# A change to a kernel

A Trainium2 kernel in raw Bass. Each change is traced through the code before it is run; then its result is given, and at the end why.

## The inputs

From the reference program:

~~~python
D_MODEL = 1024
BATCH = 1
SEQ = 256
DEPTH = 2
GRID_W = 64
CTX_LEN = 256
EPS = 1e-6
CONV_DIM = 512
CONV_WIDTH = 31
MLSTM_HEADS = 4
MLSTM_QK = 64
MLSTM_V = 128
MLSTM_CHUNK = 64
AB_SIZES = (CONV_DIM, CONV_DIM, MLSTM_HEADS * MLSTM_QK, MLSTM_HEADS * MLSTM_QK,
            MLSTM_HEADS * MLSTM_V, MLSTM_HEADS * MLSTM_V, 4 * MLSTM_HEADS)
AB_IN = sum(AB_SIZES)
AB_OUT = CONV_DIM + MLSTM_HEADS * MLSTM_V
MLA_HEADS = 16
MLA_Q_LORA = 512
MLA_KV_LORA = 256
MLA_NOPE = 64
MLA_ROPE = 32
MLA_V = 64
MLA_QK = MLA_NOPE + MLA_ROPE
MLA_IN = MLA_Q_LORA + MLA_KV_LORA + MLA_ROPE
ROPE_BASE = 10000.0
ATTN_BLOCK = 128
FFN_DIM = 2816
FFN_CONV_WIDTH = 3
HEAD_DIM = 64
ROPE_THETA = 10000.0
SWA_HEADS = 16
SWA_KV_HEADS = 4
SWA_WINDOW = 128
SWA_BLOCK = 128
SWA_Q = SWA_HEADS * HEAD_DIM
SWA_KV = SWA_KV_HEADS * HEAD_DIM
SWA_IN = SWA_Q + 2 * SWA_KV
NSA_HEADS = 16
NSA_KV_HEADS = 4
CMP_LEN = 32
CMP_STRIDE = 16
CMP_HIDDEN = 256
SEL_BLOCK = 64
SEL_TOPN = 16
NSA_WINDOW = 512
def setup_inputs(seed=0):
    out = dict(first_inputs(seed))
    for name, value in second_inputs(seed + 1).items():
        if name != "x":
            out[name + "_2"] = value
    return out
def setup_inputs(seed=0):
    import zlib
    import numpy as np
    out = dict(_drawn_inputs(seed))
    spreads = {}
    factors = {'ab_conv_b': 6.993,
     'ab_ln_b': 8.0,
     'ab_head_gain': 3.324,
     'mla_q_norm': 7.595,
     'mla_kv_norm': 4.507,
     'mla_q_gain': 8.0,
     'mla_k_gain': 8.0,
     'ffn_conv_b': 6.928,
     'a_sinks_2': 22.32,
     'b_cmp_pos_k_2': 8.0,
     'b_cmp_pos_v_2': 3.825,
     'b_cmp_k_w1_2': 4.328,
     'b_cmp_k_w2_2': 3.83}
    for name, (base, spread) in spreads.items():
        noise = np.random.default_rng([zlib.crc32(name.encode()), seed]).standard_normal(out[name].shape)
        drawn = base * np.exp(spread * noise) if base else spread * noise
        out[name] = jnp.asarray(drawn.astype(out[name].dtype))
    for name, factor in factors.items():
        out[name] = (out[name] * factor).astype(out[name].dtype)
    return out
~~~

## The kernel

This version passes the check below. Parts that the changes do not touch are left out, as marked.

~~~python
import math
import numpy as np
import concourse.bass as bass
from concourse import mybir
from concourse.alu_op_type import AluOpType as ALU
F32 = mybir.dt.float32
F32R = mybir.dt.float32r
BF16 = mybir.dt.bfloat16
U32 = mybir.dt.uint32
ACT = mybir.ActivationFunctionType
AX = mybir.AxisListType
P = 128
D = 1024
KD = D // P
T = 256
# ... lines 16 to 30 left out
ADA_CHUNKS = 6 * D // 512
EXTRA = (2 * T - 1) // (P + 1)
# ... lines 33 to 39 left out
UNIT = KD * P
# ... lines 41 to 43 left out
DQ = D // DUNIT
# ... lines 45 to 54 left out
BASE = {}
# ... lines 56 to 78 left out
def program(nc, stream, table, x_in, out, upto=None):
# ... lines 80 to 96 left out
    ps = nc.alloc_psum_tensor("ps", [P, 8, 512], F32)
# ... lines 98 to 111 left out
    masks_ready, slot_read, out_stored = sem("masks_ready"), sem("slot_read"), sem("out_stored")
# ... lines 113 to 143 left out
    def slots_read(eng, stage, n):
        eng.wait_ge(slot_read, BASE[stage] + n)
# ... lines 146 to 148 left out
    parts = nc.alloc_sbuf_tensor("parts", [P, PARTS], F32R)
    class Cut:
        def __init__(self, name, stage, W, nu):
# ... lines 152 to 154 left out
            self.x_lead = parts[:, 0:at].rearrange("p (k t) -> p k t", k=KD)
            self.x_rest = parts[:, at:2 * at].rearrange("p (k t) -> p k t", k=KD)
            w = parts[:, 2 * at:2 * at + 2 * nb * UNIT].rearrange("p (a b k c) -> p a b k c", a=2, b=nb, k=KD)
            self.w_lead, self.w_rest = w[:, 0], w[:, 1]
            self.G = Signals("cut", name + "_cut", x_lead=KD, x_rest=KD, lead=nu, rest=nu // 2, product=nu)
        def lead(self, act, g):
            if g >= self.nu:
                return
            n = BASE[self.stage] + g // UPS
            act.eng.wait_ge(weights_ready[n % NS], 16 * (n // NS + 1))
            if g >= self.buffers:
                self.G.wait(act.eng, "product", g - self.buffers + 1)
            nc.scalar.activation(self.w_lead[:, g % self.buffers], units(ring[:, n % NS, :])[:, g % UPS], ACT.Copy)\
              .then_inc(self.G["lead"], 1)
        def rest(self, dve, g):
            if g >= self.nu:
                return
            n = BASE[self.stage] + g // UPS
            self.G.wait(dve.eng, "lead", g + 1)
            nc.vector.tensor_tensor(self.w_rest[:, g % self.buffers], units(ring[:, n % NS, :])[:, g % UPS],
                                    self.w_lead[:, g % self.buffers].bitcast(F32), ALU.subtract)\
              .then_inc(slot_read if g % UPS == UPS - 1 else self.G["rest"], 1)
        def input_lead(self, act, k, src):
            nc.scalar.activation(self.x_lead[:, k, :], src, ACT.Copy).then_inc(self.G["x_lead"], 1)
        def input_rest(self, dve, k, src):
            self.G.wait(dve.eng, "x_lead", k + 1)
            nc.vector.tensor_tensor(self.x_rest[:, k, :], src, self.x_lead[:, k, :].bitcast(F32), ALU.subtract)\
              .then_inc(self.G["x_rest"], 1)
        def unit(self, pe, g, dst, t0=0):
            if g % UPS == UPS - 1:
                slots_read(pe.eng, self.stage, g // UPS + 1)
            else:
                assert pe.slots.n == BASE[self.stage] + g // UPS
                pe.slots.n += 1
                self.G.wait(pe.eng, "rest", g // UPS + 1)
            wl, wr = self.w_lead[:, g % self.buffers], self.w_rest[:, g % self.buffers]
            for k in range(KD):
                if g == 0:
                    self.G.wait(pe.eng, "x_rest", k + 1)
                xl, xr = self.x_lead[:, k, t0:], self.x_rest[:, k, t0:]
# ... lines 195 to 220 left out
    def ada_products(pe, layer, first, count):
        if first == 0:
# ... lines 223 to 225 left out
        for s in range(first, first + count):
# ... lines 227 to 234 left out
            mm.then_inc(slot_read, 1)
    def ada_turns(pe, layer, first, count):
        for chunk in range(first, first + count):
# ... lines 238 to 246 left out
    def ada_rows_out(eng, copy, layer, first, count):
        for chunk in range(first, first + count):
# ... lines 249 to 311 left out
    def mixer0():
# ... lines 313 to 338 left out
        def tensor(pe):
# ... lines 340 to 348 left out
            mm.then_inc(slot_read, 1)
            for s, banks in enumerate([(5, 6), (0, 1)]):
# ... lines 351 to 357 left out
                mm.then_inc(slot_read, 1)
            eng.wait_ge(sem("conv_in_ready"), 4)
            eng.wait_ge(sem("m_qk_ready"), 2)
            for s in range(2):
# ... lines 362 to 366 left out
                mm.then_inc(slot_read, 1)
# ... lines 368 to 370 left out
            for s, banks in enumerate([(0, 1), (4, 2)]):
# ... lines 372 to 376 left out
                mm.then_inc(slot_read, 1)
# ... lines 378 to 427 left out
        def scalar(act):
            eng = act.eng
            C.lead(act, 0)
# ... lines 431 to 433 left out
            C.lead(act, 1)
            for b in range(4):
                for c in range(2):
                    C.lead(act, 2 * b + C.buffers + c)
# ... lines 438 to 448 left out
            for n, bank in enumerate((5, 6, 0, 1)):
                slots_read(eng, "ab", 6 + n // 2)
                nc.scalar.activation(qk[:, n, :], ps[:, bank, :], ACT.Copy,
                                     scale=(1.0 if n < 2 else QK_M ** -0.5)).then_inc(sem("m_qk_ready"), 1)
            slots_read(eng, "ab", 9)
            for t, bank in enumerate((2, 3, 5, 6)):
                nc.scalar.activation(v1[:, t, :, 0:V_M], ps[:, bank, :].rearrange("p (h v) -> p h v", h=HEADS_M),
                                     ACT.Copy).then_inc(sem("m_v_ready"), 1)
# ... lines 457 to 460 left out
            nc.scalar.activation(gcol[:, :, :], ps[:, 3, :].rearrange("p (t r) -> p t r", t=4), ACT.Copy)\
# ... lines 462 to 466 left out
            for i in range(2 * HEADS_M):
# ... lines 468 to 480 left out
                ada_rows_out(eng, lambda o, v: nc.scalar.activation(o, v, ACT.Copy), 1,
# ... lines 482 to 500 left out
        def vector(dve):
            eng = dve.eng
            eng.wait_ge(sem("m_borders_ready"), 1)
            C.rest(dve, 0)
            for k in range(KD):
                C.input_rest(dve, k, h[:, k, :])
            C.rest(dve, 1)
            for b in range(4):
                for c in range(2):
                    C.rest(dve, 2 * b + C.buffers + c)
# ... lines 511 to 518 left out
            dve.add(nc.vector.tensor_tensor(mx, mx, lfs, ALU.subtract))
# ... lines 520 to 532 left out
            for r in (f, g):
                dve.add(nc.vector.tensor_tensor(rows[r, :], gi[r, :], cum[r, :], ALU.subtract))
# ... lines 535 to 543 left out
            nc.vector.scalar_tensor_tensor(rows[32:36, :], cum[f, :], -1.0, mx[f, :], ALU.mult, ALU.subtract)
            nc.vector.scalar_tensor_tensor(rows[96:100, :], cum[g, :], -1.0, mx[g, :], ALU.mult, ALU.subtract)\
# ... lines 546 to 608 left out
            for b in range(4):
                nc.vector.tensor_tensor(u[:, b, :], u[:, b, :], ps[:, 7, :], ALU.subtract)\
# ... lines 611 to 628 left out
    def out_proj(name, plan, c0, ready, layer=None, gate=None, src=None):
# ... lines 630 to 636 left out
        def scalar(act):
            for g in range(2):
                C.lead(act, g)
# ... lines 640 to 642 left out
            for g in range(2, KD):
                C.lead(act, g)
        def vector(dve):
            for g in range(2):
                C.rest(dve, g)
            for k in range(KD):
                C.input_rest(dve, k, src[:, k, c0:NTOK])
            for g in range(2, C.buffers):
                C.rest(dve, g)
            for m in range(KD):
                C.rest(dve, m + C.buffers)
# ... lines 654 to 667 left out
    def ffn(name, nblk, c0, conv, layer, gate, src_ready, src):
# ... lines 669 to 679 left out
        def tensor(pe):
# ... lines 681 to 687 left out
            for q in range(DQ):
                if q >= 2:
                    R.wait(pe.eng, "x", 2 * (q - 1))
                for f in range(nblk):
# ... lines 692 to 697 left out
                    if n % DPS == DPS - 1:
                        mm.then_inc(slot_read, 1)
        def scalar(act):
            C.lead(act, 0)
# ... lines 702 to 704 left out
            for g in range(1, C.buffers):
                C.lead(act, g)
            for f in range(nblk):
                for c in range(2):
                    C.lead(act, 2 * f + C.buffers + c)
# ... lines 710 to 719 left out
        def vector(dve):
            C.rest(dve, 0)
            for k in range(KD):
                C.input_rest(dve, k, src[:, k, c0:NTOK])
            for g in range(1, C.buffers):
                C.rest(dve, g)
            for f in range(nblk):
                for c in range(2):
                    C.rest(dve, 2 * f + C.buffers + c)
# ... lines 729 to 749 left out
    def attention(name, n_it, scores, segments, factors, values, exp_scale, before):
# ... lines 751 to 787 left out
        def scalar(act):
            for step in range(n_it + 2):
# ... lines 790 to 805 left out
                if step >= 2:
                    it = step - 2
                    head, i = it // TT, it % TT
                    if head % 2 == 1 and i == TT - 1:
                        G.wait(act.eng, "out", it + 1)
                        nc.scalar.activation(h[:, head // 2, T:NTOK], ps[:, 6 + (head // 2) % 2, 0:T], ACT.Copy)\
# ... lines 812 to 870 left out
    def mla_proj():
# ... lines 872 to 892 left out
        S = lambda s: sem(f"mla_{s}")
        def tensor(pe):
            eng = pe.eng
            for s in range(2):
# ... lines 897 to 903 left out
                mm.then_inc(slot_read, 1)
# ... lines 905 to 909 left out
            mm.then_inc(slot_read, 1)
# ... lines 911 to 927 left out
            for n in range(3):
# ... lines 929 to 933 left out
                mm.then_inc(slot_read, 1)
            w0 = pe.slots.take().rearrange("p (n k c) -> p n k c", n=2, k=2)
            w1 = pe.slots.take().rearrange("p (n k c) -> p n k c", n=2, k=2)
            for n in range(len(tiles)):
                if n + 1 < len(tiles) and tiles[n + 1][0] == "k":
# ... lines 939 to 944 left out
                    for c in range(4):
# ... lines 946 to 951 left out
                        else:
                            mm.then_inc(slot_read, 1)
# ... lines 954 to 961 left out
        def scalar(act):
# ... lines 963 to 969 left out
            nc.scalar.activation(kr[:, :, :], ps[:, 6, 0:4 * ROPE].rearrange("p (t c) -> p t c", t=4), ACT.Copy)\
# ... lines 971 to 975 left out
            for n in range(3):
                slots_read(eng, "mla_uq", n + 1)
                for t in range(2):
                    nc.scalar.activation(q_raw[:, t, n * 512:(n + 1) * 512], ps[:, 2 * n + t, :], ACT.Copy)\
                      .then_inc(S("q_raw"), 1)
            def fill(n):
# ... lines 982 to 985 left out
                if kind == "q":
                    eng.wait_ge(S("q_raw"), 6)
                    nc.scalar.activation(tile.rearrange("p h c -> p (h c)"), q_raw[:, t, :], ACT.Copy)\
                      .then_inc(S("tile"), 1)
                else:
                    for c in range(4):
                        ukv_chunk_done(eng, t, c)
                        nc.scalar.activation(tile[:, 4 * c:4 * c + 4, 0:NOPE],
                                             ps[:, c, :].rearrange("p (h c) -> p h c", h=4)[:, :, 0:NOPE], ACT.Copy)\
                          .then_inc(S("k_taken"), 1)
                    nc.scalar.activation(tile[:, :, NOPE:QK_MLA], kr[:, t:t + 1, :].to_broadcast([P, H_MLA, ROPE]),
                                         ACT.Copy).then_inc(S("tile"), 1)
# ... lines 998 to 1021 left out
        def turned_out(eng, unit, n, c):
# ... lines 1023 to 1026 left out
            if unit is nc.scalar:
                if 4 * n + c:
                    eng.wait_ge(S("turned"), 4 * n + c)
                nc.scalar.activation(dst, src, ACT.Copy).then_inc(S("turned"), 1)
# ... lines 1031 to 1033 left out
        def vector(dve):
# ... lines 1035 to 1051 left out
            for n, (kind, t) in enumerate(tiles):
# ... lines 1053 to 1074 left out
                else:
# ... lines 1076 to 1085 left out
                    nc.vector.tensor_tensor(r1, tm[:, 0], tm[:, 1], ALU.subtract)
# ... lines 1087 to 1102 left out
    def layer_norm(name, after, which):
# ... lines 1104 to 1116 left out
        def vector(dve):
            after(dve.eng, KD)
            G.wait(dve.eng, "mean", 1)
            for k in range(KD):
                nc.vector.tensor_tensor(cen[:, k, :], x[:, k, T:NTOK], ps[:, 0, 0:T], ALU.subtract)\
# ... lines 1122 to 1141 left out
    def swa():
# ... lines 1143 to 1150 left out
        S = lambda s: sem(f"swa_{s}")
# ... lines 1152 to 1155 left out
        def tensor(pe):
# ... lines 1157 to 1166 left out
            mm.then_inc(slot_read, 1)
            rotate_tensor(pe, name, jobs, lambda n: pe.eng.wait_ge(S("copied"), 10), (4, 5, 6, 7))
        def scalar(act):
            C.lead(act, 0)
# ... lines 1171 to 1173 left out
            for g in range(1, C.buffers):
                C.lead(act, g)
            for b in range(10):
                C.lead(act, b + C.buffers)
                C.done(act.eng, b + 1)
                dst = q[:, b, :] if b < 8 else k[:, b - 8, :]
                nc.scalar.activation(dst, ps[:, b % 8, 0:T], ACT.Copy).then_inc(S("copied"), 1)
            slots_read(act.eng, "swa_in", 6)
            for t in range(TT):
                nc.scalar.activation(v[:, t, :], ps[:, 2 + t, 0:T], ACT.Copy).then_inc(S("v"), 1)
        def vector(dve):
            C.rest(dve, 0)
            for k in range(KD):
                C.input_rest(dve, k, x[:, k, T:NTOK])
            for g in range(1, 10):
                C.rest(dve, g)
# ... lines 1190 to 1240 left out
    def nsa():
# ... lines 1242 to 1258 left out
        S = lambda s: sem(f"nsa_{s}")
# ... lines 1260 to 1273 left out
        def tensor(pe):
# ... lines 1275 to 1280 left out
            for s in range(2):
# ... lines 1282 to 1286 left out
                mm.then_inc(slot_read, 1)
# ... lines 1288 to 1295 left out
            for n in range(2):
# ... lines 1297 to 1299 left out
                for m in range(2):
# ... lines 1301 to 1304 left out
                    mm.then_inc(slot_read, 1)
# ... lines 1306 to 1319 left out
        def scalar(act):
            eng = act.eng
            C.lead(act, 0)
# ... lines 1323 to 1325 left out
            for g in range(1, C.buffers):
                C.lead(act, g)
            for b in range(16):
                C.lead(act, b + C.buffers)
                C.done(eng, b + 1)
                dst = q[:, b, :] if b < 8 else kvs[:, (b - 8) // 2, b % 2, :]
                nc.scalar.activation(dst, ps[:, b % 8, 0:T], ACT.Copy).then_inc(S("copied"), 1)
            slots_read(eng, "nsa_in", 10)
            for t in range(TT):
                nc.scalar.activation(v[:, t, :, :], ps[:, t, :].rearrange("p (n c) -> p n c", n=2), ACT.Copy)\
# ... lines 1336 to 1344 left out
            nc.scalar.activation(kcc, ps[:, 3, 0:NB], ACT.Copy).then_inc(S("kcc"), 1)
            eng.wait_ge(S("vcc_done"), 1)
            nc.scalar.activation(vcc[0:NCMP, :, :], ps[0:NCMP, 2, 0:KV2 * HD].rearrange("p (g c) -> p g c", g=KV2),
                                 ACT.Copy).then_inc(S("vcc"), 1)
        def vector(dve):
            eng = dve.eng
            C.rest(dve, 0)
            for k in range(KD):
                C.input_rest(dve, k, x[:, k, T:NTOK])
            for g in range(1, 16):
                C.rest(dve, g)
# ... lines 1356 to 1399 left out
        att = attention("nsa", H2 * TT, scores, segments, factors, values, HD ** -0.5,
                        before)
        return dict(name=name, tensor=tensor, scalar=scalar, vector=vector), att
    def moe():
        NR = NEXP + EXTRA
        NU, ND = F2, F2 * D // SLOT
        NSL = NU + ND
        GRP = 4
        NG = NU // GRP
        FAR = 1e6
        x_tok, hid, t1, hT, S_, Sg, GT, y, lg, mx8, ix8, pick, gate, RK, GV, sel, part, sm = carve(
            TT * D, F2 * P, 2 * GRP * P, 2 * GRP * P, TT * P, TT * P, T, D, TT * NEXP, TT * NEXP, TT * NEXP,
            2 * TT * NEXP, TT * NEXP, TT * (NR + 1), TT * (NR + 1), EXTRA * NEXP, EXTRA * NEXP, 96)
        x_tok = x_tok.rearrange("p (t k c) -> p t k c", t=TT, k=KD)
        CUTS, NC = 4, 2 * NU
        x_lead = parts[:, 0:UNIT].rearrange("p (k s) -> p k s", k=KD)
        x_rest = parts[:, UNIT:2 * UNIT].rearrange("p (k s) -> p k s", k=KD)
        w_cut = parts[:, 2 * UNIT:(2 + 2 * CUTS) * UNIT].rearrange("p (a b k c) -> p a b k c", a=2, b=CUTS, k=2)
        hid = hid.rearrange("p (f s) -> p f s", f=F2)
        t1 = t1.rearrange("p (b c) -> p b c", b=2)
        hT = hT.rearrange("p (b c) -> p b c", b=2)
        S_ = S_.rearrange("p (t s) -> p t s", t=TT)
        Sg = Sg.rearrange("p (t s) -> p t s", t=TT)
        lg = lg.rearrange("p (t e) -> p t e", t=TT)
        mx8 = mx8.rearrange("p (t e) -> p t e", t=TT)
        ix8u = ix8.bitcast(U32).rearrange("p (t e) -> p t e", t=TT)
        pick = pick.rearrange("p (n t e) -> p n t e", n=2, t=TT)
        gate = gate.rearrange("p (t e) -> p t e", t=TT)
        RK = RK.rearrange("p (t r) -> p t r", t=TT)
        GV = GV.rearrange("p (t r) -> p t r", t=TT)
        sel = sel.rearrange("p (j e) -> p j e", j=EXTRA)
        part = part.rearrange("p (j e) -> p j e", j=EXTRA)
        rounds_u = nc.alloc_sbuf_tensor("rounds", [P, 1 + EXTRA], U32)
        first = BASE["moe"]
        S = lambda s: sem(f"moe_{s}")
        iota8 = col("iota")[:, 0:NEXP]
        def round_count(eng):
            eng.wait_ge(S("rounds"), 1)
            return eng.value_load(rounds_u[0:1, 0:1], min_val=NEXP, max_val=NR)
        def extra_slots(sync):
            sp = sync.eng
            n = round_count(sp)
            with sp.If(n > NEXP):
                with sp.Fori(NEXP, n) as r:
                    e = sp.value_load(rounds_u[0:1, bass.ds(r - (NEXP - 1), 1)], min_val=0, max_val=NEXP - 1)
                    for i in range(NSL):
                        s = (first + i) % NS
                        sp.wait_ge(slot_read, r * NSL + (first + i + 1 - NS))
                        sp.dma_start(ring[:, s, :],
                                     stream[bass.ds(e * NSL + (first + i), 1), :, :].rearrange("o p c -> (o p) c"))\
                          .then_inc(weights_ready[s], 16)
        def gather(eng):
            for k in range(KD):
                for t in range(TT):
                    mm = nc.tensor.matmul(ps[:, 2 + k // 4, (k % 4) * P:(k % 4 + 1) * P], x_tok[:, t, k, :],
                                          S_[:, t, :], start=(t == 0), stop=(t == TT - 1))
            mm.then_inc(S("gathered"), 1)
        def tensor(pe):
            eng = pe.eng
            rw = col("router").rearrange("p (k e) -> p k e", k=KD)
            for k in range(KD):
                signals["ln3"].wait(eng, "x", k + 1)
            for t in range(TT):
                for k in range(KD):
                    mm = nc.tensor.matmul(ps[:, 7, t * NEXP:(t + 1) * NEXP], x[:, k, T + t * P:T + (t + 1) * P],
                                          rw[:, k, :], start=(k == 0), stop=(k == KD - 1))
            mm.then_inc(S("logits"), 1)
            for t in range(TT):
                for k in range(KD):
                    mm = nc.tensor.transpose(ps[:, 2 + 2 * t + k // 4, (k % 4) * P:(k % 4 + 1) * P],
                                             x[:, k, T + t * P:T + (t + 1) * P], ident)
                mm.then_inc(S("x_turn"), 1)
            eng.wait_ge(S("picked"), 1)
            R = ps[:, 7, 64:64 + 3 * NEXP].rearrange("p (n e) -> p n e", n=3)
            for c, ops in enumerate([[("before", 0)], [("before", 1), ("over1024", 0)],
                                     [("over1024", 0), ("over1024", 1)]]):
                ops = [(m, n, t) for m, t in ops for n in range(2)]
                for j, (m, n, t) in enumerate(ops):
                    mm = nc.tensor.matmul(R[:, c, :], col(m), pick[:, n, t, :], start=(j == 0), stop=(j == len(ops) - 1))
            mm.then_inc(S("ranked"), 1)
# ... lines 1480 to 1486 stand in the diff
                    return ring[:, (first + i) % NS, :]
                def hidden_turn(g):
                    eng.wait_ge(S("hidden"), r * NG + (g + 1))
# ... lines 1490 to 1496 stand in the diff
                eng.wait_ge(S("x_rest"), r * 2 + 2)
                for g in range(NG):
                    if g >= 2:
                        eng.wait_ge(S("hidden"), r * NG + (g - 1))
                    for i in range(8 * g, 8 * g + 8):
                        if i % 2:
                            eng.wait_ge(slot_read, r * NSL + (first + i // 2 + 1))
                        else:
                            eng.wait_ge(S("rest"), r * NU + (i // 2 + 1))
                        dst = ps[:, 2 * (g % 2) + i // 4 % 2, :]
                        for m in range(2):
                            k = 2 * (i % 4) + m
                            wl, wr = w_cut[:, 0, i % CUTS, m, :], w_cut[:, 1, i % CUTS, m, :]
                            nc.tensor.matmul(dst, x_lead[:, k, :], wl, start=(k == 0), stop=False)
# ... lines 1511 to 1526 stand in the diff
                        w = slot(NU + f // 2).rearrange("p (f c) -> p f c", f=2)
                    for c in range(2):
                        mm = nc.tensor.matmul(ps[:, 4 + c, :], hid[:, f, :], w[:, f % 2, c * 512:(c + 1) * 512],
# ... lines 1530 to 1546 stand in the diff
            nc.scalar.activation(lg[:, :, :], ps[:, 7, 0:TT * NEXP].rearrange("p (t e) -> p t e", t=TT), ACT.Copy)\
              .then_inc(S("lg"), 1)
            for t in range(TT):
                eng.wait_ge(S("x_turn"), t + 1)
                nc.scalar.activation(x_tok[:, t, :, :], ps[:, 2 + 2 * t:4 + 2 * t, :].rearrange("p a (k c) -> p (a k) c", c=P),
# ... lines 1552 to 1557 stand in the diff
                    if i >= NC:
                        return
                    q = first + i // 2
                    eng.wait_ge(weights_ready[q % NS], r * (16 * NSL // NS) + 16 * (q // NS + 1))
                    if i >= CUTS:
                        eng.wait_ge(S("product"), r * NC + (i - CUTS + 1))
                    nc.scalar.activation(w_cut[:, 0, i % CUTS], ring[:, q % NS, (i % 2) * UNIT:(i % 2 + 1) * UNIT]
                                         .rearrange("p (k c) -> p k c", k=2), ACT.Copy).then_inc(S("lead"), 1)
                def hidden_out(g):
                    eng.wait_ge(S("turn"), r * NG + (g + 1))
# ... lines 1568 to 1581 stand in the diff
                    eng.wait_ge(S("product"), r * NC + 8 * (g + 1))
                    if g >= 2:
                        eng.wait_ge(S("hidden"), r * NG + (g - 1))
                    nc.scalar.activation(t1[:, g % 2, :], ps[:, 2 * (g % 2), :], ACT.Silu).then_inc(S("silu"), 1)
                    if g >= 1:
                        hidden_out(g - 1)
                    if g == 3:
# ... lines 1589 to 1596 stand in the diff
            ins.then_inc(signal, 1)
        def vector(dve):
            eng = dve.eng
            eng.wait_ge(S("lg"), 1)
            for t in range(TT):
                dve.add(nc.vector.max(mx8[:, t, :], lg[:, t, :]))
            dve.settle()
            for t in range(TT):
                dve.add(nc.vector.max_index(ix8u[:, t, :], mx8[:, t, :], lg[:, t, :]))
            dve.settle()
            nc.vector.tensor_tensor(sm[:, 0:2], mx8[:, :, 1], mx8[:, :, 0], ALU.subtract).then_inc(S("diff"), 1)
            dve.add(nc.vector.tensor_copy(sm[:, 4:8].rearrange("p (t n) -> p t n", t=TT), ix8u[:, :, 0:2]))
            dve.settle()
            for t in range(TT):
                for m in range(2):
                    ins = nc.vector.tensor_scalar(pick[:, m, t, :], iota8, sm[:, 4 + 2 * t + m:5 + 2 * t + m], None,
                                                  ALU.is_equal)
            ins.then_inc(S("picked"), 1)
            eng.wait_ge(S("picked"), 1)
            eng.wait_ge(S("exp"), 1)
            dve.add(nc.vector.tensor_scalar(sm[:, 8:10], sm[:, 2:4], 1.0, None, ALU.add))
            dve.settle()
            dve.add(nc.vector.reciprocal(sm[:, 10:12], sm[:, 8:10]))
            dve.settle()
            dve.add(nc.vector.tensor_tensor(sm[:, 12:14], sm[:, 10:12], sm[:, 2:4], ALU.mult))
            dve.settle()
            for t in range(TT):
                dve.add(nc.vector.tensor_scalar(gate[:, t, :], pick[:, 0, t, :], sm[:, 10 + t:11 + t], None, ALU.mult))
            dve.settle()
            for t in range(TT):
                dve.add(nc.vector.scalar_tensor_tensor(GV[:, t, 0:NEXP], pick[:, 1, t, :], sm[:, 12 + t:13 + t],
                                                       gate[:, t, :], ALU.mult, ALU.add))
            dve.settle()
            dve.add(nc.vector.tensor_tensor(gate[:, :, :], pick[:, 0, :, :], pick[:, 1, :, :], ALU.add))
            dve.settle()
            dve.add(nc.vector.tensor_scalar(gate[:, :, :], gate[:, :, :], -FAR, FAR, ALU.mult, ALU.add))
            dve.add(nc.vector.memset(RK[:, :, NR:NR + 1], FAR))
            dve.add(nc.vector.memset(GV[:, :, NR:NR + 1], 0.0))
            dve.settle()
            eng.wait_ge(S("ranked"), 1)
            R = ps[:, 7, 64:64 + 3 * NEXP].rearrange("p (n e) -> p n e", n=3)
            dve.add(nc.vector.scalar_tensor_tensor(RK[:, :, 0:NEXP], R[:, 0:2, :], float(D), gate[:, :, :],
                                                   ALU.mult, ALU.add))
            ovf, num, zero = sm[:, 24:32], sm[:, 32:40], sm[:, 40:48]
            dve.add(nc.vector.tensor_scalar(ovf, R[:, 2, :], float(D), P + 0.5, ALU.mult, ALU.is_gt))
            dve.add(nc.vector.memset(zero, 0.0))
            dve.settle()
            select(slice(0, 1), S("sel"))
            dve.add(nc.vector.tensor_tensor_scan(num, ovf, zero, 0.0, ALU.add, ALU.add))
            dve.settle()
            for j in range(EXTRA):
                dve.add(nc.vector.scalar_tensor_tensor(sel[:, j, :], num, float(j + 1), ovf, ALU.is_equal, ALU.mult))
            dve.settle()
            dve.add(nc.vector.tensor_scalar(sm[:, 48:49], num[:, NEXP - 1:NEXP], float(NEXP), None, ALU.add))
            def chosen(row, out_):
                dve.add(nc.vector.tensor_tensor(part[:, :, :], sel[:, :, :], row.to_broadcast([P, EXTRA, NEXP]), ALU.mult))
                dve.settle()
                dve.add(nc.vector.tensor_reduce(out_, part[:, :, :], AX.X, ALU.add))
                dve.settle()
            chosen(iota8.rearrange("p (o e) -> p o e", o=1), sm[:, 49:49 + EXTRA])
            nc.vector.tensor_copy(rounds_u[:, :], sm[:, 48:49 + EXTRA]).then_inc(S("rounds"), 1)
            for t in range(TT):
                chosen(RK[:, t:t + 1, 0:NEXP], sm[:, 56:56 + EXTRA])
                dve.add(nc.vector.tensor_scalar(RK[:, t, NEXP:NR], sm[:, 56:56 + EXTRA], float(P), None, ALU.subtract))
                chosen(GV[:, t:t + 1, 0:NEXP], GV[:, t, NEXP:NR])
            dve.settle()
            signals["ln3"].wait(eng, "x", KD)
# ... lines 1664 to 1669 stand in the diff
                    if i >= NC:
                        return
                    eng.wait_ge(S("lead"), r * NC + (i + 1))
                    nc.vector.tensor_tensor(w_cut[:, 1, i % CUTS],
                                            ring[:, (first + i // 2) % NS, (i % 2) * UNIT:(i % 2 + 1) * UNIT]
# ... lines 1675 to 1689 stand in the diff
                ins.then_inc(S("sg"), 1)
                for g in range(NG):
                    for j in range(8):
                        rest(8 * g + CUTS + j)
                    eng.wait_ge(S("silu"), r * NG + (g + 1))
                    if g >= 2:
# ... lines 1696 to 1711 stand in the diff
    def add(*items):
        for s in items:
            stages.append(s)
    def done(name, key):
        return lambda eng, n=None: signals[name].wait(eng, key, KD if n is None else n)
    def mixer0_ready(eng):
        eng.wait_ge(sem("mix0_cat"), 4)
        eng.wait_ge(sem("mix0_cat_h"), 4)
    def moe_ready(eng, n):
        eng.wait_ge(sem("moe_x"), n)
    add(start(), ada0())
    add(modulate("mix0_mod", 0, 0, 0, lambda eng: eng.wait_ge(x_ready, 16)), mixer0())
    add(out_proj("mix0_out", "ab_out", 0, mixer0_ready, 0, 2))
    add(modulate("ffn0_mod", 0, 0, 3, done("mix0_out", "x")))
    add(ffn("ffn0", FC, 0, True, 0, 5, lambda act, k: h_block_ready(act, "ffn0_mod", 0, k), h))
    add(modulate("mla_mod", 1, 0, 0, done("ffn0", "x")), mla_proj(), mla_attention())
    add(out_proj("mla_out", "mla_out", T, done("mla_att", "pair"), 1, 2))
    add(modulate("ffn1_mod", 1, T, 3, done("mla_out", "x")))
    add(ffn("ffn1", FC, T, True, 1, 5, lambda act, k: h_block_ready(act, "ffn1_mod", T, k), h))
    add(*swa())
    add(out_proj("swa_out", "swa_out", T, done("swa", "pair")))
    add(layer_norm("ln1", done("swa_out", "x"), 0))
    add(ffn("swiglu", F2, T, False, None, None, lambda act, k: signals["ln1"].wait(act.eng, "x", k + 1), x))
    add(layer_norm("ln2", done("swiglu", "x"), 1))
    add(*nsa())
    add(out_proj("nsa_out", "nsa_out", T, done("nsa", "pair")))
    add(layer_norm("ln3", done("nsa_out", "x"), 2))
    add(moe())
    add(layer_norm("ln4", moe_ready, 3))
    final = "ln4"
    used = NSLOT
    if upto is not None:
        n = [s["name"] for s in stages].index(upto[0])
        stages = stages[:n + 1]
        final, used = upto[1], upto[2]
    class Engine:
        def __init__(self, eng, steps):
            self.eng = eng
            own = Steps(eng, steps)
            self.add, self.settle = own.add, own.settle
            self.slots = Slots(eng)
    def run(engine, part):
        for s in stages:
            if part in s:
                s[part](engine)
    with nc.Block() as block:
        @block.sync
        def _(sp):
            sp.dma_start(tab[:, :], table[:, 0:NRES]).then_inc(table_ready, 16)
            sp.dma_start(arena[:, ARENA - NTAB + NRES:ARENA], table[:, NRES:NTAB]).then_inc(sem("start_masks_in"), 16)
            sp.dma_start(ring[:, 0, :], stream[0]).then_inc(weights_ready[0], 16)
            sp.dma_start(x[:, :, :], x_in).then_inc(x_ready, 16)
            for s in range(1, NS):
                sp.dma_start(ring[:, s, :], stream[s]).then_inc(weights_ready[s], 16)
            with sp.Fori(1, used // NS) as r:
                for s in range(NS):
                    sp.wait_ge(slot_read, r * NS + (s + 1 - NS))
                    sp.dma_start(ring[:, s, :], stream[bass.ds(r * NS + s, 1), :, :].rearrange("o p c -> (o p) c"))\
                      .then_inc(weights_ready[s], 16)
            for n in range(used // NS * NS, used):
                sp.wait_ge(slot_read, n + 1 - NS)
                sp.dma_start(ring[:, n % NS, :], stream[n]).then_inc(weights_ready[n % NS], 16)
            run(Engine(sp, "sync_steps"), "sync")
            signals[final].wait(sp, "x", KD)
            sp.dma_start(out, x[:, :, T:NTOK] if upto is None else x[:, :, :]).then_inc(out_stored, 16)
            sp.wait_ge(out_stored, 16)
        @block.tensor
        def _(pe):
            run(Engine(pe, "tensor_steps"), "tensor")
        @block.scalar
        def _(act):
            run(Engine(act, "scalar_steps"), "scalar")
        @block.vector
        def _(dve):
            run(Engine(dve, "vector_steps"), "vector")
        @block.gpsimd
        def _(pool):
            run(Engine(pool, "gpsimd_steps"), "gpsimd")
def blocks(w):
    k, m = w.shape[0] // P, w.shape[1] // P
# ... lines 1792 to 1806 left out
def weight_stream(i):
# ... lines 1808 to 1810 left out
    gp = np.zeros((D, P), ab.dtype)
# ... lines 1812 to 1819 left out
    parts = {
# ... lines 1821 to 1837 left out
        "moe": sum(([rows_of(w[0][e][:, c:c + 512], 4) for c in range(0, FF2, 512)
# ... lines 1839 to 1856 left out
def resident_table(i):
# ... lines 1858 to 1927 left out
    put("before", np.where(a < b, 1.0 / D, 0.0))
# ... lines 1929 to 1931 left out
def kernel(**inputs):
# ... lines 1933 to 1947 left out
    return np.ascontiguousarray(y.transpose(2, 1, 0).reshape(1, T, D))
~~~

## The check

Each version is built for the chip and then run in the instruction-level simulator with its race detector on. The run must end, and the outputs must be finite and agree with the reference within bounds. A version can fail by a data race, a semaphore race, a deadlock, NaN or inf, wrong values, a read of memory that it has not written, or a refusal by the build. The simulator fills memory that was never written with NaN and refuses most reads of bytes that still belong to an earlier tile.

## Change 1, to the kernel above

~~~diff
--- before.py
+++ after.py
@@ -1480,7 +1480,21 @@
             eng.wait_ge(S("x_tok"), 2)
             eng.wait_ge(S("sel"), 1)
             gather(eng)
+            eng.wait_ge(S("GT"), 1)
+            for c in range(2):
+                mm = nc.tensor.matmul(ps[:, 4 + c, 0:512], GT[:, 0:P], x_tok[:, 0, 4 * c:4 * c + 4, :], start=True, stop=True)
+            mm.then_inc(S("zeroed"), 1)
             n = round_count(eng)
+            def spread(r):
+                eng.wait_ge(S("GT"), r + 1)
+                eng.wait_ge(S("y_act"), r + 1)
+                eng.wait_ge(S("y_dve"), r + 1)
+                for j in range(4):
+                    for m in range(2):
+                        c = (2 * j + m) * P
+                        mm = nc.tensor.matmul(ps[:, (6, 7, 4, 5)[j], m * T:(m + 1) * T], y[:, c:c + P], GT[:, :],
+                                              start=True, stop=True)
+                    mm.then_inc(S("spread"), 1)
             with eng.Fori(0, n) as r:
                 def slot(i):
                     eng.wait_ge(weights_ready[(first + i) % NS], r * (16 * NSL // NS) + 16 * ((first + i) // NS + 1))
@@ -1490,7 +1504,7 @@
                     if g:
                         eng.wait_ge(S("hid"), r * NG + g)
                     else:
-                        eng.wait_ge(S("sum"), r * 4 + 2)
+                        eng.wait_ge(S("sum"), r * 4 + 4)
                     for j in range(GRP):
                         mm = nc.tensor.transpose(ps[:, 7, j * P:(j + 1) * P], hT[:, g % 2, j * P:(j + 1) * P], ident)
                     mm.then_inc(S("turn"), 1)
@@ -1511,16 +1525,21 @@
                             nc.tensor.matmul(dst, x_lead[:, k, :], wr, start=False, stop=False)
                             mm = nc.tensor.matmul(dst, x_rest[:, k, :], wl, start=False, stop=(k == KD - 1))
                         mm.then_inc(S("product"), 1)
-                    if g >= 1:
+                    if g == 0:
+                        spread(r)
+                    else:
                         hidden_turn(g - 1)
                     if g == 2:
                         eng.wait_ge(S("sg"), r + 1)
                         for t in range(TT):
                             mm = nc.tensor.transpose(ps[:, 6, t * P:(t + 1) * P], Sg[:, t, :], ident)
                         mm.then_inc(S("sg_turn"), 1)
+                eng.wait_ge(S("sum"), r * 4 + 6)
                 for f in range(F2):
                     if f == F2 // 2:
                         hidden_turn(NG - 1)
+                        eng.wait_ge(S("sel"), r + 2)
+                        gather(eng)
                     if f % GRP == 0:
                         eng.wait_ge(S("hid"), r * NG + (f // GRP + 1))
                     if f % 2 == 0:
@@ -1530,17 +1549,7 @@
                                               start=(f == 0), stop=(f == F2 - 1))
                     if f % 2 == 1:
                         mm.then_inc(slot_read, 1)
-                eng.wait_ge(S("sel"), r + 2)
-                gather(eng)
-                eng.wait_ge(S("GT"), r + 1)
-                eng.wait_ge(S("y_act"), r + 1)
-                eng.wait_ge(S("y_dve"), r + 1)
-                for j in range(4):
-                    for m in range(2):
-                        c = (2 * j + m) * P
-                        mm = nc.tensor.matmul(ps[:, (6, 7, 4, 5)[j], m * T:(m + 1) * T], y[:, c:c + P], GT[:, :],
-                                              start=True, stop=True)
-                    mm.then_inc(S("spread"), 1)
+            spread(n)
         def scalar(act):
             eng = act.eng
             eng.wait_ge(S("logits"), 1)
@@ -1552,6 +1561,16 @@
                                      ACT.Copy).then_inc(S("x_tok"), 1)
             eng.wait_ge(S("diff"), 1)
             nc.scalar.activation(sm[:, 2:4], sm[:, 0:2], ACT.Exp).then_inc(S("exp"), 1)
+            def tokens_lead(m, r):
+                eng.wait_ge(S("gathered"), r + 1)
+                nc.scalar.activation(x_lead[:, 4 * m:4 * m + 4, :], ps[:, 2 + m, :].rearrange("p (k s) -> p k s", k=4),
+                                     ACT.Copy).then_inc(S("x_lead"), 1)
+            def outputs(r):
+                eng.wait_ge(S("zeroed"), 1)
+                eng.wait_ge(slot_read, r * NSL + first)
+                nc.scalar.activation(y[:, 0:512], ps[:, 4, :], ACT.Copy).then_inc(S("y_act"), 1)
+            for m in range(2):
+                tokens_lead(m, 0)
             n = round_count(eng)
             with eng.Fori(0, n) as r:
                 def lead(i):
@@ -1568,14 +1587,9 @@
                     nc.scalar.activation(hid[:, GRP * g:GRP * g + GRP, :],
                                          ps[:, 7, :].rearrange("p (j s) -> p j s", j=GRP), ACT.Copy)\
                       .then_inc(S("hid"), 1)
-                lead(0)
-                lead(1)
-                eng.wait_ge(S("gathered"), r + 1)
-                for m in range(2):
-                    nc.scalar.activation(x_lead[:, 4 * m:4 * m + 4, :], ps[:, 2 + m, :].rearrange("p (k s) -> p k s", k=4),
-                                         ACT.Copy).then_inc(S("x_lead"), 1)
-                lead(2)
-                lead(3)
+                for i in range(CUTS):
+                    lead(i)
+                outputs(r)
                 for g in range(NG):
                     for j in range(8):
                         lead(8 * g + CUTS + j)
@@ -1589,8 +1603,9 @@
                         eng.wait_ge(S("sg_turn"), r + 1)
                         nc.scalar.activation(GT[:, :], ps[:, 6, 0:T], ACT.Copy).then_inc(S("GT"), 1)
                 hidden_out(NG - 1)
-                eng.wait_ge(slot_read, r * NSL + (first + NSL))
-                nc.scalar.activation(y[:, 0:512], ps[:, 4, :], ACT.Copy).then_inc(S("y_act"), 1)
+                for m in range(2):
+                    tokens_lead(m, r + 1)
+            outputs(n)
         def select(r, signal):
             for t in range(TT):
                 ins = nc.vector.tensor_scalar(S_[:, t, :], col("iota"), RK[:, t, r], None, ALU.is_equal)
@@ -1664,6 +1679,25 @@
             for m in range(2):
                 nc.vector.tensor_scalar(x[:, 4 * m:4 * m + 4, 0:T], x[:, 4 * m:4 * m + 4, T:NTOK], ALPHA, None,
                                         ALU.mult).then_inc(S("sum"), 1)
+            nc.vector.memset(GT[:, :], 0.0).then_inc(S("GT"), 1)
+            def tokens_rest(m, r):
+                eng.wait_ge(S("x_lead"), r * 2 + (m + 1))
+                nc.vector.tensor_tensor(x_rest[:, 4 * m:4 * m + 4, :], ps[:, 2 + m, :].rearrange("p (k s) -> p k s", k=4),
+                                        x_lead[:, 4 * m:4 * m + 4, :].bitcast(F32), ALU.subtract)\
+                  .then_inc(S("x_rest"), 1)
+            def outputs(r):
+                eng.wait_ge(S("zeroed"), 1)
+                eng.wait_ge(slot_read, r * NSL + first)
+                nc.vector.tensor_copy(y[:, 512:D], ps[:, 5, :]).then_inc(S("y_dve"), 1)
+            def sums(r):
+                eng.wait_ge(S("sum"), r * 4 + 2)
+                for j in range(4):
+                    eng.wait_ge(S("spread"), r * 4 + (j + 1))
+                    acc = x[:, 2 * j:2 * j + 2, 0:T]
+                    nc.vector.tensor_tensor(acc, ps[:, (6, 7, 4, 5)[j], :].rearrange("p (m t) -> p m t", m=2), acc,
+                                            ALU.add).then_inc(S("sum"), 1)
+            for m in range(2):
+                tokens_rest(m, 0)
             n = round_count(eng)
             with eng.Fori(0, n) as r:
                 def rest(i):
@@ -1675,15 +1709,9 @@
                                             .rearrange("p (k c) -> p k c", k=2),
                                             w_cut[:, 0, i % CUTS].bitcast(F32), ALU.subtract)\
                       .then_inc(slot_read if i % 2 else S("rest"), 1)
-                rest(0)
-                rest(1)
-                for m in range(2):
-                    eng.wait_ge(S("x_lead"), r * 2 + (m + 1))
-                    nc.vector.tensor_tensor(x_rest[:, 4 * m:4 * m + 4, :], ps[:, 2 + m, :].rearrange("p (k s) -> p k s", k=4),
-                                            x_lead[:, 4 * m:4 * m + 4, :].bitcast(F32), ALU.subtract)\
-                      .then_inc(S("x_rest"), 1)
-                rest(2)
-                rest(3)
+                for i in range(CUTS):
+                    rest(i)
+                outputs(r)
                 for t in range(TT):
                     ins = nc.vector.tensor_scalar(Sg[:, t, :], col("iota"), RK[:, t, bass.ds(r, 1)],
                                                   GV[:, t, bass.ds(r, 1)], ALU.is_equal, ALU.mult)
@@ -1696,16 +1724,14 @@
                         eng.wait_ge(S("turn"), r * NG + (g - 1))
                     nc.vector.tensor_tensor(hT[:, g % 2, :], t1[:, g % 2, :], ps[:, 2 * (g % 2) + 1, :], ALU.mult)\
                       .then_inc(S("hidden"), 1)
+                    if g == 0:
+                        sums(r)
                 select(bass.ds(r + 1, 1), S("sel"))
-                eng.wait_ge(slot_read, r * NSL + (first + NSL))
-                nc.vector.tensor_copy(y[:, 512:D], ps[:, 5, :]).then_inc(S("y_dve"), 1)
-                eng.wait_ge(S("sum"), r * 4 + 2)
-                for j in range(4):
-                    eng.wait_ge(S("spread"), r * 4 + (j + 1))
-                    acc = x[:, 2 * j:2 * j + 2, 0:T]
-                    nc.vector.tensor_tensor(acc, ps[:, (6, 7, 4, 5)[j], :].rearrange("p (m t) -> p m t", m=2), acc,
-                                            ALU.add).then_inc(S("sum"), 1)
-            eng.wait_ge(S("sum"), n * 4 + 2)
+                for m in range(2):
+                    tokens_rest(m, r + 1)
+            outputs(n)
+            sums(n)
+            eng.wait_ge(S("sum"), n * 4 + 6)
             for k in range(KD):
                 nc.vector.tensor_copy(x[:, k, T:NTOK], x[:, k, 0:T]).then_inc(S("x"), 1)
         return dict(name="moe", tensor=tensor, scalar=scalar, vector=vector, sync=extra_slots)
~~~

### Trace

1. The hunks in order.
- Tensor, before the loop: waits `GT` ≥ 1, multiplies `GT` by `x_tok` into banks 4 and 5, increments `zeroed`; defines `spread(r)`.
- `hidden_turn(0)`: the `sum` threshold moves from r*4+2 to r*4+4 (bank 7).
- Tensor, g loop: `spread(r)` at g == 0; a new wait `sum` ≥ r*4+6 before the f loop; `gather` moves to f == F2//2.
- Tensor tail: the old gather and spread leave the loop end; `spread(n)` follows the loop.
- Scalar: new `tokens_lead` and `outputs`; `tokens_lead(m, 0)` before the loop.
- Scalar loop: leads 0 to 3, then `outputs(r)`; `tokens_lead(m, r + 1)` at the end; the end wait on `slot_read` is gone; `outputs(n)` last.
- Vector: memset of `GT`, new `tokens_rest`, `outputs`, `sums`; rests 0 to 3, then `outputs(r)`; `sums(r)` after g == 0; `tokens_rest(m, r + 1)` at the end; `outputs(n)`, `sums(n)` and the final wait n*4+6.

2. Zero start. Are GT's bytes written before the first read? `nc.vector.memset(GT[:, :], 0.0)` increments `GT` to 1, and the tensor queue waits for 1. `x_tok` was waited at 2 before the gather, which also means that ScalarE has finished reading banks 2 to 5. Zero times finite values gives zero in banks 4 and 5, each 512 fp32 columns, one bank. `outputs(0)` waits `zeroed` ≥ 1, so `y` is zero and the round-0 spread adds nothing.

3. GT counts. memset makes 1; the copy at g == 3 of round r makes r+2. `spread(r)` waits r+1: round 0 uses the zeros, round 1 the GT of round 0, `spread(n)` that of the last round. ScalarE overwrites GT only after `sg_turn` ≥ r+1, issued on TensorE after `spread(r)`. The Trainium skill says matmuls complete in program order, so the old GT has been read.

4. Sum counts. Two scalings make 2. `sums(r)` waits 4r+2, then adds four, ending at 4r+6. j = 1 (bank 7) ends at 4r+4, the value `hidden_turn(0)` waits for; bank 6 is done earlier. The f loop writes banks 4 and 5 and waits 4r+6, after j = 3. The end, n*4+6, is the total after `sums(n)`. All agree.

5. Does g == 0 hang? TensorE does products of g = 0, then `spread(r)`, needing `y_act` and `y_dve`, which come before the g loops on ScalarE and VectorE. VectorE's `sums(r)` follows hidden 0, which needs silu 0 and product 8, both available before the spread. TensorE's g = 2 products wait hidden 1, one VectorE step beyond `sums(r)`, which needs only the spread already issued. No cycle appears here.

6. Gather moved. `select(r+1)` rewrites S_ after hidden NG-1; gather of the former round completed before `x_lead`. Gather writes banks 2 and 3 after `sel` ≥ r+2, which VectorE gives after its last read of bank 3, and silu of that group is earlier still. `tokens_lead(m, r+1)` rewrites `x_lead` after ScalarE has waited for every product of the round; `tokens_rest` follows silu and so the products too. RK has NR+1 columns, so round index n ≤ NR is inside.

7. Now the removed end waits. Formerly ScalarE and VectorE waited `slot_read` ≥ r*NSL + first + NSL at the end of round r, before any rest of round r+1. Now `outputs` waits `eng.wait_ge(slot_read, r * NSL + first)` after rests 0 to 3. Who increments `slot_read`? TensorE, on odd f of the down product, and VectorE, by `.then_inc(slot_read if i % 2 else S("rest"), 1)`. So `rest(1)` and `rest(3)` of round r each add one before `outputs(r)` is reached on VectorE. Must those two come after TensorE's last increments of round r-1?

8. Run round 1. The target is NSL + first. VectorE leaves round 0 through `tokens_rest(m, 1)`, which waits `x_lead`, which waits `gathered` ≥ 2. That gather is issued at f == F2//2, with half of the down product still to run, each odd f of it owing a `slot_read` increment. ScalarE then does `lead(0)` to `lead(3)` of round 1: for i < CUTS there is no `product` wait, only `weights_ready`. VectorE waits `lead` and issues the rests. `weights_ready` for slots first and first+1 of round 1 is tied to the ring: the refill waits `slot_read` NS slots back. It orders the rests only after the slot NS places earlier, not after the last down slot. NS is on a line left out; with any ring of two or more slots, `lead(1)` needs at most all but the last down slot counted.

9. So the count at the wait can be: first + NSL - 2 from all completed slots (f = F2-3 and F2-1 outstanding) plus 2 from `rest(1)` and `rest(3)`. That equals the target. ScalarE's and VectorE's `outputs(1)` then read banks 4 and 5 while TensorE still accumulates there. With a ring of two slots one increment can still be replaced, by `rest(1)`. Could another wait close it? `zeroed` ≥ 1 was met in round 0; `sum`, `hidden` and `turn` concern earlier work. Nothing closes it.

10. The same shift hits the refill. The sync queue frees a slot at `slot_read` ≥ a count, assuming increments in slot order; here a rest's increment can stand in for an unfinished down slot, and the weight load may overwrite a slot that TensorE still reads. TensorE's own waits at odd i (first + i//2 + 1) still need that rest's increment, since all former rounds together supply at most r*NSL + first; but at i = 1 `rest(3)` can stand in for TensorE's last down increment there too.

11. Round 0 is safe: the earlier stages' slots are all read before ln3's results. `outputs(n)`, after the loop, has no rests of a further round before it and is safe too. Rounds 1 to n-1 are exposed, and n ≥ NEXP, above one.

12. Weighing. Sums, GT, banks and the zero start hold. The fault is `slot_read`: increments from TensorE and VectorE that nothing orders can both satisfy the threshold in `outputs(r)` and in the refill. The consequences are a PSUM bank 4/5 conflict and incomplete `y`, but the unordered increments at the wait itself are met first, before the access they guard. A semaphore race is forecast, with a data race as the nearest alternative.

Verdict before the run: it fails with a semaphore race (chance of passing: 7 in 100).

### Result

The version failed with a semaphore race.

~~~text
SemaphoreRace: DVE (I-16241) increments semaphore 103:slot_read from 253 to 254 and is not ordered after SP (I-16658)'s wait for it >= 252, which can be met by PE (I-10164) (incremented it to 252) and also by this update: on hardware the wait may pass after either.
~~~

## Trying a fix

Steps 7 to 10 found it, step 10 for this waiter: SP's refill waits `slot_read` >= 252, PE made 252, DVE's unordered rest takes 253 to 254. Every VectorE increment of a round must follow TensorE's last one of the former round; `outputs(r)` before `rest(1)` supplies that.

~~~diff
--- before.py
+++ after.py
@@ -1710,7 +1710,8 @@
                                             w_cut[:, 0, i % CUTS].bitcast(F32), ALU.subtract)\
                       .then_inc(slot_read if i % 2 else S("rest"), 1)
-                for i in range(CUTS):
+                rest(0)
+                outputs(r)
+                for i in range(1, CUTS):
                     rest(i)
-                outputs(r)
                 for t in range(TT):
                     ins = nc.vector.tensor_scalar(Sg[:, t, :], col("iota"), RK[:, t, bass.ds(r, 1)],
~~~

`rest(0)` increments only `rest`; `outputs(r)` then waits for r*NSL + first before `rest(1)` can touch `slot_read`. That orders each VectorE increment after all counts of former rounds, for the refill and for ScalarE's `outputs(r)` alike. TensorE's down product needs nothing from the held rests, so no cycle appears. All semaphore totals stay the same. The remaining risk is a fault that this early message hid, such as one in the moved gather or spread. Chance of passing: 86 in 100.

The patched version passed the check.

The run confirms that a VectorE wait for the full count before `rest(1)` clears the race; on a chip the patched version was not run. This cures the fault. It gives up the overlap of VectorE's rests 1 to 3 with the down product's tail; `rest(0)` and ScalarE's leads keep theirs. Restoring VectorE's wait for `r * NSL + (first + NSL)` after `tokens_rest(m, r + 1)` would also mend it, holding `rest(0)` too.

## Why change 1 failed

The deciding rule comes from the message: a wait may pass after either of two increments when the later one is ordered neither after the wait nor after those it counted. Before the change, VectorE's end-of-round wait for `r * NSL + (first + NSL)` protected these lines.

By the code a chip could be harmed (not run): the refill `dma_start` could overwrite a ring slot TensorE still reads.

The trace in hindsight. The forecast was right. Steps 7, 8 and 10 decide it: the removed waits, the early gather, and a rest's increment that "can stand in for an unfinished down slot" at the refill. Step 12 puts `outputs(r)` first; the message names SP's wait, the refill case of step 10.

Step 5 is false in "one VectorE step beyond `sums(r)`": for g = 2 the wait is `r * NG + 1`, met by group 0's `hidden`, which VectorE issues before `sums(r)`. Its no-cycle finding stands.

Step 9's replacement of two increments rests on the left-out NS. Its bank 4 and 5 conflict (not run) is gone from the patched version, since VectorE's `slot_read` increments of a round now follow the full count.

To carry over. When a change moves or deletes a wait at a loop's end, check each semaphore that two engines increment: an engine's early increment of the next round must stay ordered, for each wait that it could help to meet, either after that wait or after the increments that the wait counts. Otherwise it can stand in for an increment that the other engine still owes.
